# A change to a kernel

A Trainium2 kernel in raw Bass. Each change is traced through the code before it is run; then its result is given, and at the end why.

## The inputs

From the reference program:

~~~python
D_MODEL = 1024
BATCH = 1
SEQ = 512
DEPTH = 1
DEC_BATCH = 8
DEC_SEQ = 1
PAST_LEN = 1024
PAGE_SIZE = 128
SSD_EXPAND = 2
D_INNER = SSD_EXPAND * D_MODEL
SSD_HEAD_DIM = 64
SSD_HEADS = D_INNER // SSD_HEAD_DIM
SSD_GROUPS = 4
SSD_STATE = 128
CONV_W = 4
CONV_DIM = D_INNER + 2 * SSD_GROUPS * SSD_STATE
SSD_CHUNK = 128
DT_MIN = 0.001
DT_MAX = 0.1
N_HEADS = 16
N_KV_HEADS = 4
HEAD_DIM = 64
ATTN_WIDTH = N_HEADS * HEAD_DIM
KV_WIDTH = N_KV_HEADS * HEAD_DIM
IDX_HEADS = 8
IDX_DIM = 64
IDX_SCALE = (IDX_HEADS ** -0.5) * (IDX_DIM ** -0.5)
TOPK_MAX = 256
ROPE_THETA = 10000.0
Q_BLOCK = 128
D_FF = ((8 * D_MODEL // 3 + 255) // 256) * 256
EPS = 1e-6
IN_SIZES = (D_INNER, CONV_DIM, SSD_HEADS, ATTN_WIDTH, KV_WIDTH, KV_WIDTH,
            IDX_HEADS * IDX_DIM, IDX_DIM, IDX_HEADS, D_MODEL, D_MODEL)
N_IN = sum(IN_SIZES)
kernel_name = "hybrid_ssd_dsa_gated_decoder_step"
~~~

The reference program's inputs, by name, type and shape:

~~~text
x_prompt: float32 [1, 512, 1024]
x_sample: float32 [8, 1, 1024]
cache_k: float32 [1, 80, 128, 4, 64]
cache_v: float32 [1, 80, 128, 4, 64]
cache_idx_k: float32 [1, 80, 128, 64]
state_ssm: float32 [1, 8, 32, 64, 128]
state_conv: float32 [1, 8, 3, 3072]
page_table: int32 [8, 8]
g_mix_pre: float32 [1, 1024]
w_in: float32 [1, 1024, 9320]
g_idx_k: float32 [1, 64]
b_idx_k: float32 [1, 64]
conv_w: float32 [1, 4, 3072]
conv_b: float32 [1, 3072]
dt_bias: float32 [1, 32]
a_log: float32 [1, 32]
d_skip: float32 [1, 32]
g_ssd: float32 [1, 2048]
w_ssd_out: float32 [1, 2048, 1024]
w_attn_out: float32 [1, 1024, 1024]
w_o: float32 [1, 1024, 1024]
g_mix_post: float32 [1, 1024]
g_ffn_pre: float32 [1, 1024]
w_gate_up: float32 [1, 1024, 5632]
w_down: float32 [1, 2816, 1024]
g_ffn_post: float32 [1, 1024]
~~~

## The kernel

This version passes the check below. Parts that the changes do not touch are left out, as marked.

~~~python
from contextlib import ExitStack
import concourse.bass as bass
import numpy as np
from concourse import mybir
F32 = mybir.dt.float32
F32R = mybir.dt.float32r
I32 = mybir.dt.int32
ALU = mybir.AluOpType
ACT = mybir.ActivationFunctionType
AX_X = mybir.AxisListType.X
P = 128
D = 1024
TP = 512
NS = 8
T = TP + NS
HB = T // 2
NBLK = TP // P
KD = D // P
PAST, PAGE = 1024, 128
NPG = PAST // PAGE
DI = 2 * D
HS, HDS, GS, NST = 32, 64, 4, 128
RH = HS // GS
CW = 4
CD = DI + 2 * GS * NST
NX = DI // P
NC = CD // P
NH, NKV, HD = 16, 4, 64
AW, KW = NH * HD, NKV * HD
NQ = AW // P
IH, IDM = 8, 64
NI = IH * IDM // P
# ... lines 33 to 36 left out
DFF = ((8 * D // 3 + 255) // 256) * 256
NF = DFF // P
EPS = 1e-6
NEG = -1.0e30
GONE = -3.0e38
C_Z = 0
C_XBC = DI
C_DT = C_XBC + CD
C_Q = C_DT + HS
C_K = C_Q + AW
C_V = C_K + KW
C_QI = C_V + KW
C_KI = C_QI + IH * IDM
C_GA = C_KI + IDM + IH
C_GB = C_GA + D
NMISC = IDM + IH + HS
U_T, U_Q, U_X, U_Z, U_G = 0, 5, 5 + NI + NQ, 5 + NI + NQ + NC, 5 + NI + NQ + NC + NX
U_SO = U_G + 2 * KD
U_AO = U_SO + 2 * KD
U_WO = U_AO + KD
U_GU = U_WO + KD
# ... lines 58 to 60 left out
O_T = KD
# ... lines 62 to 65 left out
O_SO = O_G + 2 * KD
O_AO = O_SO + KD
O_WO = O_AO + KD
O_GU = O_WO + KD
O_DN = O_GU + 2 * NF
L_Y, L_A, L_M, L_F, L_AH = KD, KD + NX, KD + NX + NQ, 2 * KD + NX + NQ, 3 * KD + NX + NQ
N_Y, N_F = KD, KD + NX
Q_O, Q_X, Q_D = KD, 2 * KD, 3 * KD
DN_K = (8, 8, NF - 16)
K_ID, K_ONE, K_UT, K_ROT, K_CAUS = 0, P, 2 * P, 3 * P, 4 * P
# ... lines 76 to 81 left out
K_END = K_DGN + NS
# ... lines 83 to 101 left out
        rows = cos[b * P:(b + 1) * P] if b < 4 else cos[TP:]
        c[:len(rows), K_COSK + 32 * b:K_COSK + 32 * (b + 1)] = rows
        rows = sin[b * P:(b + 1) * P] if b < 4 else sin[TP:]
# ... lines 105 to 109 left out
class Core:
    def __init__(self, nc, ctx):
        base = nc.sbuf_base + (-nc.sbuf_base) % 64
        def at(name, shape, offset, dtype=F32):
            return nc.alloc_sbuf_tensor_at(name, [P] + shape, dtype, offset=base + offset)
# ... lines 115 to 117 left out
        self.cst = at("cst", [K_END], 24576)
        offset = 24576 + 4 * K_END
        def small(name, cols):
            nonlocal offset
            t = at(name, [cols], offset)
            offset += 4 * cols + (-4 * cols) % 32
            return t
        self.prm = small("prm", 168)
        self.bcp = small("bcp", 224)
        self.rst = small("rst", T)
# ... lines 128 to 134 left out
        self.neg_a = small("neg_a", HS)
        self.dcol = small("dcol", NX)
# ... lines 137 to 146 left out
        self.xds = small("xds", NX * NS)
# ... lines 148 to 152 left out
        self.eps = small("eps", 1)
        self.zero = small("zero", 1)
        self.mx = small("mx", 8)
        self.nb = small("nb", 8)
# ... lines 157 to 174 stand in the diff
        self.xtoks = at("xtoks", [D], r2 + 16384)
        self.sq = at("sq", [2, T], r2 + 20480)
# ... lines 177 to 186 stand in the diff
        self.vtok = at("vtok", [5, KW], r5 + 10400)
        self.misc = at("misc", [5, NMISC], r5 + 15520)
# ... lines 189 to 192 left out
        self.csr = at("csr", [CD], r8)
        self.ktok = at("ktok", [5, KW], r8)
# ... lines 195 to 211 left out
        self.pt = at("pt", [4, TP], r8 + 21504)
        self.eqs = at("eqs", [9 * P], r8)
# ... lines 214 to 221 stand in the diff
        self.cbm = at("cbm", [P], r5 + 8320)
        self.btok = at("btok", [P], r5 + 8832)
# ... lines 224 to 226 left out
        self.xdt = at("xdt", [512], r8 + 16512)
# ... lines 228 to 241 left out
        self.yah = at("yah", [NQ, T], r3, F32R)
        self.yal = at("yal", [NQ, T], r4 + 8320, F32R)
        self.mh = at("mh", [KD, T], r8, F32R)
        self.ml = at("ml", [KD, T], r8 + 16640, F32R)
# ... lines 246 to 250 left out
        self.fh = at("fh", [KD, T], r8, F32R)
        self.fl = at("fl", [KD, T], r8 + 16640, F32R)
        self.ah = at("ah", [NF, T], r1, F32R)
        self.al = at("al", [NF, T], r1 + 45760, F32R)
        self.gs = at("gs", [T], r5 + 8320)
        self.up = at("up", [T], r5 + 10400)
        self.dt = at("dt", [KD, T], r8)
        self.dsq = at("dsq", [2, T], r8 + 16640)
        self.yout = at("yout", [10, 4 * P], r8)
        self.ps = ctx.enter_context(nc.psum_tensor("psum", [P, 8, 512], F32))
class Sems:
    def __init__(self, nc, ctx):
        def sem(name):
            return ctx.enter_context(nc.semaphore(name))
        self.acc_made = sem("acc_made")
        self.av_done = sem("av_done")
        self.bcb_in = sem("bcb_in")
        self.blank_made = sem("blank_made")
# ... lines 269 to 276 left out
        self.const_in = sem("const_in")
# ... lines 278 to 286 left out
        self.dve_step = sem("dve_step")
        self.ea_made = sem("ea_made")
        self.eps_made = sem("eps_made")
# ... lines 290 to 300 left out
        self.hd_made = sem("hd_made")
        self.hi_half_made = sem("hi_half_made")
        self.hi_made = sem("hi_made")
        self.hn_made = sem("hn_made")
        self.hst_copied = sem("hst_copied")
# ... lines 306 to 311 stand in the diff
        self.kdup_made = sem("kdup_made")
        self.ki_made = sem("ki_made")
# ... lines 314 to 318 left out
        self.kv_made = sem("kv_made")
# ... lines 320 to 325 left out
        self.lo_half_made = sem("lo_half_made")
# ... lines 327 to 332 left out
        self.out_done = sem("out_done")
# ... lines 334 to 336 left out
        self.prm_copied = sem("prm_copied")
# ... lines 338 to 345 stand in the diff
        self.qsm_made = sem("qsm_made")
# ... lines 347 to 357 left out
        self.sh_made = sem("sh_made")
        self.smask_made = sem("smask_made")
        self.split_done = sem("split_done")
        self.sq_ready = sem("sq_ready")
        self.ss_done = sem("ss_done")
        self.state_in = sem("state_in")
        self.state_out = sem("state_out")
        self.std_made = sem("std_made")
# ... lines 366 to 379 left out
        self.unit_done = sem("unit_done")
# ... lines 381 to 389 left out
        self.wid_made = sem("wid_made")
# ... lines 391 to 396 stand in the diff
        self.y_made = sem("y_made")
        self.yas_made = sem("yas_made")
        self.yd_done = sem("yd_done")
        self.yo_copied = sem("yo_copied")
        self.yo_done = sem("yo_done")
        self.yo_out = sem("yo_out")
        self.yot_done = sem("yot_done")
# ... lines 404 to 415 left out
def program(nc, io):
    with ExitStack() as ctx:
        k, s = Core(nc, ctx), Sems(nc, ctx)
        raw_in, psum_free = (s.raw_in0, s.raw_in1), (s.psum_free0, s.psum_free1)
        page_in, state_in, cb_in = (s.page_in0, s.page_in1), (s.hst_in0, s.hst_in1), (s.cb_in0, s.cb_in1)
        tail_out, g_in = (s.tail_out0, s.tail_out1), (s.g_in0, s.g_in1, s.g_in2, s.g_in3)
        v_in = (s.v_in0, s.v_in1, s.v_in2, s.v_in3, s.v_in4)
        ps, ST, YHT, YL, KP, VP = k.ps, k.ST, k.YHT, k.YL, k.KP, k.VP
        cache_k, cache_v = (io[n].rearrange("l n t g d -> l n t (g d)") for n in ("cache_k", "cache_v"))
        ident = k.cst[:, K_ID:K_ID + P]
        ones = k.cst[:, K_ONE:K_ONE + P]
        rot = k.cst[:, K_ROT:K_ROT + P]
        w_in = io["w_in"][0].rearrange("(k p) n -> p k n", p=P)
        def dram(name, shape):
            return nc.dram_tensor(name, shape, F32, kind="Internal").ap()
# ... lines 431 to 441 left out
        def halves(ap):
            return ap.rearrange("p (a n) -> p a n", a=2)
        def two_banks(bank):
            return ps[:, bank:bank + 2, :].rearrange("p a n -> p (a n)")[:, 0:T]
        page_table = k.pages[0:1, :].bitcast(I32)
        def load_pages(eng, b, dst, cache, sem, parts=(0, 1)):
            for part in parts:
                first, last = part * NPG // 2, cache.shape[1] - 1
                page = [eng.value_load(page_table[0:1, b * NPG + first + j:b * NPG + first + j + 1], min_val=0, max_val=last) for j in range(NPG // 2)]
                for j in range(NPG // 2):
                    eng.dma_start(dst[:, first + j, :], cache[0, bass.ds(page[j], 1)].rearrange("o t d -> t (o d)")).then_inc(sem, 16)
# ... lines 453 to 461 left out
        def _(sp):
            def load(slot, src, cols=P, first=0, nk=KD):
                sp.dma_start(k.raw[:, slot, 0:nk, first:first + cols], src).then_inc(raw_in[slot], 16)
            def unit(u, src, **kw):
                if u >= 2:
                    sp.wait_ge(s.split_done, u - 1)
                load(u % 2, src, **kw)
# ... lines 469 to 471 left out
            def unit_source(u):
# ... lines 473 to 479 left out
                first, u0 = (C_GA, U_G) if u >= U_G else (C_Z, U_Z)
# ... lines 481 to 487 stand in the diff
                (96, 0, io["conv_b"][0].rearrange("(m c) -> m c", c=P)),
                (120, 0, io["g_mix_pre"][0].rearrange("(m c) -> m c", c=P)),
# ... lines 490 to 493 left out
            ):
                sp.dma_start(pr[row:row + src.shape[0], slot, :], src).then_inc(s.const_in, 16)
            for col, n, src in ((0, HS, io["dt_bias"]), (32, HS, io["a_log"]), (64, HS, io["d_skip"]),
# ... lines 497 to 505 stand in the diff
            sp.dma_start(page_table, io["page_table"].rearrange("b g -> (b g)").unsqueeze(0)).then_inc(s.state_in, 16)
            unit(2, w_in[:, :, C_K + P:C_K + 2 * P])
            unit(3, w_in[:, :, C_V:C_V + P])
            sp.dma_start(io["conv_sample"][0, :, 0:CW - 2, :], io["state_conv"][0, :, 1:CW - 1, :]).then_inc(s.out_done, 16)
            for m in (KD - 2, KD - 1):
# ... lines 511 to 522 stand in the diff
                sp.dma_start(io["k_prompt"][0, 0, b * P:(b + 1) * P], kk[:, b]).then_inc(s.out_done, 16)
            sp.dma_start(io["k_sample"][0, :, 0], kk[0:NS, 4]).then_inc(s.out_done, 16)
# ... lines 525 to 528 left out
            sp.dma_start(io["idx_k_prompt"][0, 0].rearrange("(b p) d -> p b d", p=P), k.kln[:, 0:NBLK, 0, :]).then_inc(s.out_done, 16)
            sp.dma_start(io["idx_k_sample"][0, :, 0], k.kln[0:NS, 4, 0, :]).then_inc(s.out_done, 16)
# ... lines 531 to 542 stand in the diff
            sp.dma_start(d_dd, k.wid[0:NS, :]).then_inc(s.bounce_out, 16)
# ... lines 544 to 664 left out
            with sp.Fori(0, KD // 2) as i:
                for j in range(6):
                    k0, nk = sum(DN_K[:j % 3]), DN_K[j % 3]
# ... lines 668 to 674 stand in the diff
                else:
                    sp.dma_start(io["y_sample"][:, 0, cols], k.yout[0:NS, n, :]).then_inc(s.yo_out, 16)
# ... lines 677 to 679 left out
        def _(pool):
            pool.memset(k.zero[:], 0.0).then_inc(s.zero_made, 1)
            pool.wait_ge(s.zero_made, 1)
            def split(slot, arrived, made, used, cols=P, nk=KD):
                pool.wait_ge(raw_in[slot], arrived)
                if used is not None:
                    pool.wait_ge(s.unit_done, used)
                raw, hi, lo = (t[:, slot, 0:nk, 0:cols] for t in (k.raw, k.wh, k.wl))
                pool.tensor_tensor(hi, raw, k.zero[:].unsqueeze(1).to_broadcast([P, nk, cols]), ALU.add).then_inc(s.hi_made, 1)
                pool.wait_ge(s.hi_made, made)
                pool.tensor_tensor(lo, raw, hi.bitcast(F32), ALU.subtract).then_inc(s.split_done, 1)
            def arrived(u):
                return 16 * (u // 2 + 1 + (u % 2 == 0))
            for u in range(5):
                split(u % 2, arrived(u), u + 1, u - 1 if u >= 2 else None, cols=P if u else NMISC)
            def units(u0, n):
                with pool.Fori(0, n // 2) as i:
                    for j in range(2):
                        u = u0 + j
                        split(u % 2, arrived(u) + 16 * i, u + 1 + 2 * i, u - 1 + 2 * i)
# ... lines 700 to 706 stand in the diff
            with pool.Fori(0, KD // 2) as i:
                for j in range(6):
                    u = U_DN + j
                    split(u % 2, arrived(u) + 48 * i, u + 1 + 6 * i, u - 1 + 6 * i, nk=DN_K[j % 3])
        @block.tensor
# ... lines 712 to 740 stand in the diff
                    mm = pe.matmul(ps[:, 5 + h, 0:HB], ones, src[:, m % 2, h * HB:(h + 1) * HB], start=(m == 0), stop=(m == KD - 1))
                mm.then_inc(s.ss_done, 1)
            for m in range(KD):
                if m >= 2:
                    free(m)
                for b in range(NBLK):
                    pe.transpose(ps[:, 2 * (m % 2), b * P:(b + 1) * P], k.xtok[:, b, m * P:(m + 1) * P], ident)
                pe.transpose(ps[:, 2 * (m % 2) + 1, 0:NS], k.xtoks[0:NS, m * P:(m + 1) * P], ident[0:NS, 0:NS]).then_inc(s.xt_done, 1)
# ... lines 749 to 754 stand in the diff
                if u >= 2:
                    pe.wait_ge(s.kv_made, u - 1)
                a = 4 + 2 * (u % 2)
# ... lines 758 to 769 stand in the diff
                pe.wait_ge(psum_free[(O_Q + j) % 2], (O_Q + j) // 2 + i)
                pe.wait_ge(s.split_done, U_Q + j + 1 + 2 * i)
# ... lines 772 to 792 left out
            for g in range(NKV + 1):
                if g >= 2:
                    pe.wait_ge(s.kt_copied, g - 1)
                for b in range(5):
                    rows, bank = (P, 4 + 2 * (g % 2)) if b < 4 else (NS, 5 + 2 * (g % 2))
                    src = (k.kdup[0:rows, b, g] if g < NKV else k.kln[0:rows, b]).rearrange("p c d -> p (c d)")
                    tr = pe.transpose(ps[:, bank, b % 4 * P:b % 4 * P + rows], src, ident[0:rows, 0:rows])
                tr.then_inc(s.kt_done, 1)
            pe.wait_ge(s.kt_copied, NKV + 1)
# ... lines 802 to 812 stand in the diff
                    mm = pe.matmul(ps[:, 6, (b * NPG + 2 * q) * IH:(b * NPG + 2 * q + 2) * IH], k.kit[:, b % 2, q, :], qsi[:, b, :], start=True, stop=True)
# ... lines 814 to 828 left out
            for qb in range(1, NBLK):
                for h in range(IH):
                    if n >= 4:
                        pe.wait_ge(s.rel_made, n - 3)
                    f = 64 * (h % 2)
# ... lines 834 to 841 stand in the diff
                        unit((u0 + j) % 2, o0 + j, xh, xl).then_inc(s.unit_done, 1)
            projections(U_X, O_X, NC, h_hi, h_lo)
            for g in range(NC // 4):
# ... lines 845 to 849 left out
                for q in range(4):
                    tr = pe.transpose(ps[0:CW - 1 + NS, 4 + g % 2, q * P:(q + 1) * P], k.tail[:, 4 * g + q, :], ident)
                tr.then_inc(s.tail_done, 1)
            pe.wait_ge(s.conv_made, NC)
            for g in range(2 * GS):
                tr = pe.transpose(ps[0:NS, 6 + g // 4, g % 4 * P:(g % 4 + 1) * P], k.xbc[:, NX + g, TP:T], ident)
            tr.then_inc(s.tail_done, 1)
            for i in range(NBLK * NKV):
# ... lines 858 to 872 left out
                for r in range(4):
                    pe.wait_ge(s.p_made, 4 * i + r + 1)
                    for t in range(qb + 1):
# ... lines 876 to 883 stand in the diff
                                       start=(t == 0), stop=(t == qb))
                mm.then_inc(s.av_done, 1)
                pe.wait_ge(s.ytok_made, i + 1)
                for q in range(2):
                    tr = pe.transpose(ps[:, 5, q * P:(q + 1) * P], k.yat[:, q * P:(q + 1) * P], ident)
                tr.then_inc(s.yt_done, 1)
            def y_turn(st):
                pe.wait_ge(s.sy_made, st + 1)
                for q in range(4):
                    tr = pe.transpose(ps[:, 6, q * P:(q + 1) * P], k.sy[:, q * P:(q + 1) * P], ident)
# ... lines 894 to 962 left out
            pe.wait_ge(s.msks_made, 1)
# ... lines 964 to 970 stand in the diff
                    if b:
# ... lines 972 to 974 left out
                    for e in range(4):
                        n = 4 * q + e
                        tr = pe.transpose(ps[:, 4 + q, e * P:(e + 1) * P], KP[b % 2][:, n // 2, n % 2 * P:(n % 2 + 1) * P], ident)
# ... lines 978 to 992 left out
            for n in range(2 * KD):
# ... lines 994 to 1018 left out
                    row_values(1)
# ... lines 1020 to 1028 stand in the diff
                    if m >= 1:
                        square_sum(m - 1, src, before)
                square_sum(n - 1, src, before)
# ... lines 1032 to 1044 stand in the diff
                k0 = 0
                for q, nk in enumerate(DN_K):
                    u = U_DN + 3 * m + q
                    pe.wait_ge(s.split_done, u + 1)
# ... lines 1049 to 1059 stand in the diff
                        tr = pe.transpose(ps[0:rows, n % 4, e * P:(e + 1) * P], k.x1[:, 4 * q + e, b * P:b * P + rows], ident)
                    tr.then_inc(s.yot_done, 1)
        @block.scalar
        def _(act):
            def run(out, src, func, scale=1.0, bias=0.0, **kw):
# ... lines 1065 to 1070 stand in the diff
            copy(k.prm[:], ps[:, 4, 0:168]).then_inc(s.prm_copied, 1)
# ... lines 1072 to 1087 stand in the diff
            def by_feature(u):
                o, cols = O_T + u, P if u else NMISC
                act.wait_ge(s.unit_done, u + 1)
                copy(halves(k.kvf[0:cols, u, :]), pair(o)[0:cols]).then_inc(psum_free[o % 2], 1)
            def by_token(u):
                act.wait_ge(s.kv_turned, u + 1)
                a, cols = 4 + 2 * (u % 2), P if u else NMISC
                dst = k.vtok if u >= 3 else k.ktok if u else k.misc
                first = (u - 1) % 2 * P if u else 0
# ... lines 1097 to 1194 left out
            for i in range(NBLK * NKV):
                qb, g = i // NKV, i % NKV
                kq = (qb + 1) * P
# ... lines 1198 to 1211 stand in the diff
                run(halves(k.zst[:]), pair(O_Z + i), ACT.Tanh, scale=0.5).then_inc(s.zt_made, 1)
                act.wait_ge(s.yt_done, i + 1)
# ... lines 1214 to 1311 left out
            with act.Fori(0, NF) as i:
# ... lines 1313 to 1317 left out
                copy(k.ah[:, bass.ds(i, 1), :].rearrange("p o t -> p (o t)"), k.up[:]).then_inc(s.hi_half_made, 1)
            for m in range(KD):
# ... lines 1320 to 1326 stand in the diff
        def _(dve):
            count = [0]
            def step(ins):
                count[0] += 1
                ins.then_inc(s.dve_step, 1)
                dve.wait_ge(s.dve_step, count[0])
            tt, ts, stt = dve.tensor_tensor, dve.tensor_scalar, dve.scalar_tensor_tensor
            dve.memset(k.eps[:], EPS).then_inc(s.eps_made, 1)
            dve.memset(k.sct[:], NEG)
            dve.memset(k.qsi[:], 0.0)
# ... lines 1337 to 1353 stand in the diff
                scaled(0)
# ... lines 1355 to 1361 left out
            dve.wait_ge(s.std_made, 1)
            step(dve.reciprocal(k.rst[:], k.rst[:]))
# ... lines 1364 to 1369 stand in the diff
                step(tt(t1, src(hi), sin, ALU.mult))
# ... lines 1371 to 1447 left out
            rels = k.rels[:].rearrange("p (b g h) -> p b g h", b=NS, g=NPG)
# ... lines 1449 to 1459 left out
            dve.wait_ge(s.cum_made, 1)
# ... lines 1461 to 1466 stand in the diff
                acc = k.sc[:, qb - 1, 0:kq]
                for h in range(IH):
                    w = k.wis[:, qb * IH + h:qb * IH + h + 1]
                    dve.wait_ge(s.rel_made, n + 1)
                    rel = k.rel[:, n % 2, 0:kq]
                    if h == 0:
                        ins = ts(acc, rel, w, None, ALU.mult)
                    else:
                        dve.wait_ge(s.acc_made, n)
                        ins = stt(acc, rel, w, acc, ALU.mult, ALU.add)
# ... lines 1477 to 1530 left out
            for e in range(2):
                es = slice(64 * e, 64 * e + 64)
                dve.tensor_copy(k.dtb[es, :].rearrange("p (j b) -> p j b", b=NS), heads[es, e, 0])
                ins = dve.tensor_copy(k.deb[es, :].rearrange("p (j b) -> p j b", b=NS), heads[es, e, 1])
# ... lines 1535 to 1538 left out
            dve.wait_ge(s.xds_made, 1)
# ... lines 1540 to 1546 stand in the diff
                kq = (qb + 1) * P
                if i >= 1:
                    dve.wait_ge(s.nb_made, i)
                for r in range(4):
# ... lines 1551 to 1553 left out
                    ins = dve.tensor_tensor_reduce(k.sb[:, r, 0:kq], ps[:, 4 + r, 0:kq], masks[qb], 1.0, GONE, ALU.add, ALU.max, k.mx[:, r:r + 1])
# ... lines 1555 to 1557 left out
                ts(k.nb[:, 0:4], k.mx[:, 0:4], -SM_SCALE, None, ALU.mult).then_inc(s.nb_made, 1)
# ... lines 1559 to 1567 stand in the diff
                dve.wait_ge(s.av_done, i + 1)
                if i >= 1:
                    dve.wait_ge(s.yt_done, i)
                tt(k.yat[:].rearrange("p (r d) -> p r d", r=4), ps[:, 4, 0:4 * HD].rearrange("p (r d) -> p r d", r=4),
                   k.ri[:, 0:4].unsqueeze(2).to_broadcast([P, 4, HD]), ALU.mult).then_inc(s.ytok_made, 1)
# ... lines 1573 to 1596 stand in the diff
            tt(xs_s, by_tile(k.ysq), by_tile(k.ysm), ALU.add).then_inc(s.ysm_made, 1)
# ... lines 1598 to 1769 left out
    arrays, io = {}, {}
# ... lines 1771 to 1773 left out
        io[name] = nc.dram_tensor("in_" + name, a.shape, mybir.dt.from_np(a.dtype), kind="ExternalInput").ap()
    for name, shape in OUTPUTS:
        io[name] = nc.dram_tensor("out_" + name, shape, F32, kind="ExternalOutput").ap()
# ... lines 1777 to 1779 left out
~~~

## The check

Each version is built for the chip and then run in the instruction-level simulator with its race detector on. The run must end, and the outputs must be finite and agree with the reference within bounds. A version can fail by a data race, a semaphore race, a deadlock, NaN or inf, wrong values, a read of memory that it has not written, or a refusal by the build. The simulator fills memory that was never written with NaN and refuses most reads of bytes that still belong to an earlier tile. The race detector takes semaphore waits and drains, with what follows from them, as order. Queue order serves between TensorE's matmuls and transposes, except in the row-tile case below; on another engine it does not order a compute instruction's write after an earlier compute instruction's read, whatever the distance. It also counts as data races, when nothing orders them, two engines on one PSUM bank and 32-partition quadrant, reads included; two matmuls from different row tiles of one tiling mode into one bank and quadrant; and two Pool instructions in which different Q7 cores both read or both write the same 16 partitions, the cores being counted from each operand's start partition. A wait on an engine's compute instruction covers its earlier compute instructions. Most reads of SBUF or PSUM bytes last written under another tensor's name are refused, padding included.

## Change 1, to the kernel above

~~~diff
--- before.py
+++ after.py
@@ -157,18 +157,18 @@
         self.sm = small("sm", 8)
         self.ri = small("ri", 8)
         self.cumt = small("cumt", P)
-        self.lns = small("lns", 64)
+        self.rss = at("rss", [32], offset)
+        self.lns = small("lns", 32)
         self.pages = small("pages", 64)
         self.mxb = small("mxb", P)
         self.rsb = small("rsb", P)
-        self.rss = small("rss", 32)
         r1 = offset + (-offset) % 64
         r2 = r1 + 33280
         r3 = r2 + 33280
         r5 = r3 + 16640
         r4 = r5 + 22720
         r8 = r4 + 24960
-        assert r8 + 33280 <= nc.sbuf_usable_end - base
+        assert r8 + 33792 <= nc.sbuf_usable_end - base
         self.hh = at("hh", [KD, T], r1, F32R)
         self.hl = at("hl", [KD, T], r1 + 16640, F32R)
         self.xtok = at("xtok", [NBLK, D], r2)
@@ -177,10 +177,10 @@
         self.tmp = at("tmp", [2, T], r2 + 24640)
         self.xT = at("xT", [KD, T], r3)
         self.kvf = at("kvf", [5, T], r2)
-        self.ipg = at("ipg", [2, NPG, IDM], r2)
-        self.kit = at("kit", [2, NPG // 2, P], r2 + 4096)
-        self.rel = at("rel", [2, TP], r2 + 8192)
-        self.rels = at("rels", [NS * NPG * IH], r2 + 12288)
+        self.ipg = at("ipg", [NS, NPG, IDM], r2 + 10400)
+        self.kit = at("kit", [2, NPG // 2, P], r2 + 6144)
+        self.rel = at("rel", [2, TP], r2)
+        self.rels = at("rels", [NS * NPG * IH], r2 + 4096)
         self.xbc = at("xbc", [NC, T], r2)
         self.ktd = at("ktd", [NKV, T], r5)
         self.kid = at("kid", [T], r5 + 8320)
@@ -214,8 +214,7 @@
         self.runs = at("runs", [9 * P], r8 + 21504)
         self.bcb = at("bcb", [2 * GS * P], r4)
         self.ST = (at("state0", [8, P], r4 + 4096), at("state1", [8, P], r8 + 8192))
-        self.junk = at("junk", [P], r5 + 8320)
-        self.prods = at("prods", [7, P], r8 + 29696)
+        self.prods = at("prods", [8, P], r8 + 29696)
         self.yat = at("yat", [4 * HD], r5 + 8832)
         self.zst = at("zst", [T], r5 + 15520)
         self.ddb = at("ddb", [NS * 2 * HS], r5 + 15520)
@@ -306,6 +305,7 @@
         self.hst_done = sem("hst_done")
         self.hst_in0 = sem("hst_in0")
         self.hst_in1 = sem("hst_in1")
+        self.idx_in = sem("idx_in")
         self.ipg_copied = sem("ipg_copied")
         self.ipg_done = sem("ipg_done")
         self.isc_done = sem("isc_done")
@@ -338,8 +338,7 @@
         self.prm_done = sem("prm_done")
         self.psum_free0 = sem("psum_free0")
         self.psum_free1 = sem("psum_free1")
-        self.pt_copied_a = sem("pt_copied_a")
-        self.pt_copied_v = sem("pt_copied_v")
+        self.pt_copied = sem("pt_copied")
         self.pt_done = sem("pt_done")
         self.q_made = sem("q_made")
         self.qsi_made = sem("qsi_made")
@@ -391,6 +390,7 @@
         self.x1_made = sem("x1_made")
         self.xT_out = sem("xT_out")
         self.x_in = sem("x_in")
+        self.xb_made = sem("xb_made")
         self.xds_made = sem("xds_made")
         self.xt_done = sem("xt_done")
         self.xw_made = sem("xw_made")
@@ -481,7 +481,11 @@
                 return w_in[:, :, first + (u - u0) * P:first + (u - u0 + 1) * P]
             def tile_out(o):
                 sp.wait_ge(psum_free[o % 2], o // 2 + 1)
-            sp.dma_start(k.cst[:], io["constants"]).then_inc(s.const_in, 16)
+            sp.dma_start(k.cst[:, 0:K_UT], io["constants"][:, 0:K_UT]).then_inc(s.x_in, 16)
+            for b in range(NBLK):
+                sp.dma_start(k.xtok[:, b, :], io["x_prompt"][0, b * P:(b + 1) * P, :]).then_inc(s.x_in, 16)
+            sp.dma_start(k.xtoks[0:NS, :], io["x_sample"][:, 0, :]).then_inc(s.x_in, 16)
+            sp.dma_start(k.cst[:, K_UT:], io["constants"][:, K_UT:]).then_inc(s.const_in, 16)
             pr = k.tmp[:, :, 0:P]
             for row, slot, src in (
                 (0, 0, io["conv_w"][0].rearrange("j (m c) -> (j m) c", c=P)),
@@ -497,9 +501,6 @@
                                 (96, IDM, io["g_idx_k"]), (160, IDM, io["b_idx_k"])):
                 sp.dma_start(k.bcp[:, col:col + n], src.to_broadcast([P, n])).then_inc(s.const_in, 16)
             sp.dma_start(k.csr[0:NS * (CW - 1), :], io["state_conv"][0].rearrange("b j c -> (b j) c")).then_inc(s.state_in, 16)
-            for b in range(NBLK):
-                sp.dma_start(k.xtok[:, b, :], io["x_prompt"][0, b * P:(b + 1) * P, :]).then_inc(s.x_in, 16)
-            sp.dma_start(k.xtoks[0:NS, :], io["x_sample"][:, 0, :]).then_inc(s.x_in, 16)
             load(0, w_in[:, :, C_KI:C_KI + IDM + IH], cols=IDM + IH)
             load(0, w_in[:, :, C_DT:C_DT + HS], cols=HS, first=IDM + IH)
             unit(1, w_in[:, :, C_K:C_K + P])
@@ -511,12 +512,14 @@
                 tile_out(O_X0 + m)
             sp.dma_start(d_xT, k.xT[:]).then_inc(s.xT_out, 16)
             unit(4, w_in[:, :, C_V + P:C_V + 2 * P])
-            for m in range(NI):
-                unit(U_Q + m, w_in[:, :, C_QI + m * P:C_QI + (m + 1) * P])
-            with sp.Fori(0, NQ // 2) as i:
-                for j in range(2):
-                    sp.wait_ge(s.split_done, U_Q + NI + j - 1 + 2 * i)
-                    load((U_Q + NI + j) % 2, w_in[:, :, bass.ds(C_Q + j * P + 2 * P * i, P)])
+            sp.wait_ge(s.state_in, 32)
+            sp.wait_ge(s.lo_half_made, KD)
+            parts = [(b, part) for b in range(NS) for part in range(2)]
+            for m in range(NI + NQ):
+                first = C_QI + m * P if m < NI else C_Q + (m - NI) * P
+                unit(U_Q + m, w_in[:, :, first:first + P])
+                for b, part in parts[m * len(parts) // (NI + NQ):(m + 1) * len(parts) // (NI + NQ)]:
+                    load_pages(sp, b, k.ipg[:, b], io["cache_idx_k"], s.idx_in, parts=(part,))
             sp.wait_ge(s.kdup_made, 1)
             kk = k.kdup[:, :, :, 0, :]
             for b in range(NBLK):
@@ -531,12 +534,6 @@
             early_outs = 10 * 16
             unit(U_X, w_in[:, :, C_XBC:C_XBC + P])
             unit(U_X + 1, w_in[:, :, C_XBC + P:C_XBC + 2 * P])
-            sp.wait_ge(s.state_in, 32)
-            sp.wait_ge(s.kv_made, 5)
-            for b in range(NS):
-                if b >= 2:
-                    sp.wait_ge(s.ipg_done, b - 1)
-                load_pages(sp, b, k.ipg[:, b % 2], io["cache_idx_k"], page_in[b % 2])
             sp.wait_ge(s.sct_copied, 1)
             sp.dma_start(d_ss, k.mxb[0:72, :]).then_inc(s.bounce_out, 16)
             sp.wait_ge(s.sdd_made, 1)
@@ -668,7 +665,7 @@
                     sp.wait_ge(s.split_done, U_DN + j - 1 + 6 * i)
                     load((U_DN + j) % 2, w_dn[:, k0:k0 + nk, bass.ds(P * (j // 3) + 2 * P * i, P)], nk=nk)
             for n in range(10):
-                b, cols = n // 2, slice(4 * P * (n % 2), 4 * P * (n % 2 + 1))
+                b, cols = n % 5, slice(4 * P * (n // 5), 4 * P * (n // 5 + 1))
                 sp.wait_ge(s.yo_copied, n + 1)
                 if b < NBLK:
                     sp.dma_start(io["y_prompt"][0, b * P:(b + 1) * P, cols], k.yout[:, n, :]).then_inc(s.yo_out, 16)
@@ -700,7 +697,22 @@
             units(U_Q, U_X + 2 - U_Q)
             units(U_X + 2, NC - 2)
             units(U_Z, 2)
-            units(U_Z + 2, NBLK * NKV)
+            for i in range(NBLK * NKV):
+                b, hf = i // 2, i % 2
+                pool.wait_ge(s.bcb_in, 16 * (b + 1))
+                if i == 0:
+                    pool.wait_ge(s.xds_made, 1)
+                else:
+                    pool.wait_ge(s.sh_made, i)
+                xdt = k.xds[:].rearrange("p (j b) -> p j b", b=NS)[:, 8 * hf:8 * hf + 8, b:b + 1].rearrange("p (g q) o -> p g (q o)", g=2)
+                pool.tensor_tensor(k.prods[:].rearrange("p (g q) n -> p g q n", g=2), xdt.unsqueeze(3).to_broadcast([P, 2, 4, NST]),
+                                   k.bcb[:, 2 * hf * P:(2 * hf + 2) * P].rearrange("p (g n) -> p g n", g=2).unsqueeze(2).to_broadcast([P, 2, 4, NST]),
+                                   ALU.mult).then_inc(s.xb_made, 1)
+                u = U_Z + 2 + i
+                split(u % 2, arrived(u), u + 1, u - 1)
+                pool.wait_ge(s.xb_made, i + 1)
+                pool.wait_ge(s.hd_made, i + 1)
+                pool.tensor_tensor(ST[i % 2][:], ST[i % 2][:], k.prods[:], ALU.add).then_inc(s.hn_made, 1)
             units(U_G + 2, 2 * KD)
             units(U_SO + 2, 2 * KD + KD)
             units(U_WO + 2, KD - 2 + 2 * NF)
@@ -712,29 +724,19 @@
         def _(pe):
             def free(o, i=0):
                 pe.wait_ge(psum_free[o % 2], o // 2 + i)
-            def mm3(out, ah, al, bh, bl, n, first=True, last=True):
+            def mm3(out, ah, al, bh, bl, n, first=True, last=True, ready=None):
                 for q, (a, b) in enumerate(((ah, bh), (ah, bl), (al, bh))):
                     for t in range(n):
+                        if ready is not None and q < 2:
+                            pe.wait_ge((s.hi_half_made, s.lo_half_made)[q], ready + t + 1)
                         mm = pe.matmul(out, a(t), b(t), start=first and q == 0 and t == 0, stop=last and q == 2 and t == n - 1)
                 return mm
-            def unit(slot, o, xh, xl, n=KD, k0=0, hs=(0, 1), first=True, last=True, cols=P):
+            def unit(slot, o, xh, xl, n=KD, k0=0, hs=(0, 1), first=True, last=True, cols=P, ready=None):
                 for h in hs:
                     mm = mm3(ps[0:cols, 2 * (o % 2) + h, 0:HB], lambda t: k.wh[:, slot, t, 0:cols], lambda t: k.wl[:, slot, t, 0:cols],
-                             lambda t: xh(k0 + t)[:, h * HB:(h + 1) * HB], lambda t: xl(k0 + t)[:, h * HB:(h + 1) * HB], n, first, last)
+                             lambda t: xh(k0 + t)[:, h * HB:(h + 1) * HB], lambda t: xl(k0 + t)[:, h * HB:(h + 1) * HB], n, first, last, ready if h == hs[0] else None)
                 return mm
-            pe.wait_ge(s.const_in, 13 * 16)
-            pr = k.tmp[:, :, 0:P]
-            pe.transpose(ps[:, 4, 0:P], pr[:, 0, :], ident)
-            pe.transpose(ps[:, 4, P:P + 40], pr[0:40, 1, :], ident[0:40, 0:40]).then_inc(s.prm_done, 1)
-            pe.wait_ge(s.state_in, 32)
-            rows = NS * (CW - 1)
-            for m in range(NC):
-                if m == 20:
-                    pe.wait_ge(s.prm_copied, 1)
-                out = ps[:, 7, m * rows:(m + 1) * rows] if m < 20 else ps[:, 4, (m - 20) * rows:(m - 19) * rows]
-                tr = pe.transpose(out, k.csr[0:rows, m * P:(m + 1) * P], ident[0:rows, 0:rows])
-            tr.then_inc(s.prm_done, 1)
-            pe.wait_ge(s.x_in, 16 * 5)
+            pe.wait_ge(s.x_in, 16 * 6)
             def square_sum(m, src, before=0):
                 pe.wait_ge(s.sq_ready, before + m + 1)
                 for h in range(2):
@@ -749,6 +751,18 @@
                 if m >= 1:
                     square_sum(m - 1, k.sq)
             square_sum(KD - 1, k.sq)
+            pe.wait_ge(s.const_in, 13 * 16)
+            pr = k.tmp[:, :, 0:P]
+            pe.transpose(ps[:, 4, 0:P], pr[:, 0, :], ident)
+            pe.transpose(ps[:, 4, P:P + 40], pr[0:40, 1, :], ident[0:40, 0:40]).then_inc(s.prm_done, 1)
+            pe.wait_ge(s.state_in, 32)
+            rows = NS * (CW - 1)
+            for m in range(NC):
+                if m == 20:
+                    pe.wait_ge(s.prm_copied, 1)
+                out = ps[:, 7, m * rows:(m + 1) * rows] if m < 20 else ps[:, 4, (m - 20) * rows:(m - 19) * rows]
+                tr = pe.transpose(out, k.csr[0:rows, m * P:(m + 1) * P], ident[0:rows, 0:rows])
+            tr.then_inc(s.prm_done, 1)
             def turn(u):
                 cols = P if u else NMISC
                 pe.wait_ge(psum_free[(O_T + u) % 2], (O_T + u) // 2 + 1)
@@ -758,12 +772,11 @@
                 for b in range(NBLK):
                     pe.transpose(ps[:, a, b * P:b * P + cols], k.kvf[0:cols, u, b * P:(b + 1) * P], ident[0:cols, 0:cols])
                 pe.transpose(ps[0:NS, a + 1, 0:cols], k.kvf[0:cols, u, TP:T], ident[0:cols, 0:cols]).then_inc(s.kv_turned, 1)
-            pe.wait_ge(s.lo_half_made, KD)
             pe.wait_ge(s.prm_copied, 2)
             for u in range(5):
                 free(O_T + u)
                 pe.wait_ge(s.split_done, u + 1)
-                unit(u % 2, O_T + u, h_hi, h_lo, cols=P if u else NMISC).then_inc(s.unit_done, 1)
+                unit(u % 2, O_T + u, h_hi, h_lo, cols=P if u else NMISC, ready=None if u else 0).then_inc(s.unit_done, 1)
                 if u >= 1:
                     turn(u - 1)
             def query_unit(j, i):
@@ -802,11 +815,12 @@
             pe.wait_ge(s.qsi_made, 1)
             qsi = k.qsi[:].rearrange("p (b n) -> p b n", b=NS)
             for b in range(NS):
-                pe.wait_ge(page_in[b % 2], 16 * NPG * (b // 2 + 1))
+                if b == 0:
+                    pe.wait_ge(s.idx_in, 16 * NPG * NS)
                 if b >= 2:
                     pe.wait_ge(s.ipg_copied, b - 1)
                 for q in range(NPG // 2):
-                    tr = pe.transpose(ps[:, 4 + b % 2, q * P:(q + 1) * P], k.ipg[:, b % 2, 2 * q:2 * q + 2, :].rearrange("p g d -> p (g d)"), ident)
+                    tr = pe.transpose(ps[:, 4 + b % 2, q * P:(q + 1) * P], k.ipg[:, b, 2 * q:2 * q + 2, :].rearrange("p g d -> p (g d)"), ident)
                 tr.then_inc(s.ipg_done, 1)
                 pe.wait_ge(s.ipg_copied, b + 1)
                 for q in range(NPG // 2):
@@ -834,8 +848,13 @@
                     pe.matmul(ps[:, 4 + n % 4, 0:(qb + 1) * P], k.qall[f:f + 64, h // 2, qb * P:(qb + 1) * P], k.kid[f:f + 64, 0:(qb + 1) * P],
                               start=True, stop=True).then_inc(s.isc_done, 1)
                     n += 1
-            def projections(u0, o0, n, xh, xl):
-                with pe.Fori(0, n // 2) as i:
+            def projections(u0, o0, n, xh, xl, ready=None):
+                if ready is not None:
+                    for j in range(2):
+                        free(o0 + j)
+                        pe.wait_ge(s.split_done, u0 + j + 1)
+                        unit((u0 + j) % 2, o0 + j, xh, xl, ready=None if j else ready).then_inc(s.unit_done, 1)
+                with pe.Fori(0 if ready is None else 1, n // 2) as i:
                     for j in range(2):
                         pe.wait_ge(psum_free[(o0 + j) % 2], (o0 + j) // 2 + i)
                         pe.wait_ge(s.split_done, u0 + j + 1 + 2 * i)
@@ -876,8 +895,7 @@
                         tr = pe.transpose(ps[:, 4 + r, t * P:(t + 1) * P], k.sb[:, r, t * P:(t + 1) * P], ident)
                     tr.then_inc(s.pt_done, 1)
                 unit(u % 2, o, h_hi, h_lo, hs=(1,)).then_inc(s.unit_done, 1)
-                pe.wait_ge(s.pt_copied_a, 2 * (i + 1))
-                pe.wait_ge(s.pt_copied_v, 2 * (i + 1))
+                pe.wait_ge(s.pt_copied, 4 * (i + 1))
                 for r in range(4):
                     for t in range(qb + 1):
                         mm = pe.matmul(ps[:, 4, r * HD:(r + 1) * HD], k.pt[:, r, t * P:(t + 1) * P], k.vtok[:, t, g * HD:(g + 1) * HD],
@@ -964,7 +982,7 @@
             qsm = k.qsm[:].rearrange("p (a b h) -> p a b h", a=2, b=NS)
             pr = k.lg[:].rearrange("p (b e h) -> p b e h", b=NS, h=NH)
             def row_keys(b):
-                pe.wait_ge(page_in[b % 2], 16 * NPG * (NS // 2 + b // 2 + 1))
+                pe.wait_ge(page_in[b % 2], 16 * NPG * (b // 2 + 1))
                 if b == 0:
                     pe.wait_ge(s.gstd_made, GS + 1)
                 for q in range(4):
@@ -1020,9 +1038,7 @@
                 if n >= NS + 3:
                     row_values(n - NS - 1)
             row_values(NS - 1)
-            pe.wait_ge(s.lo_half_made, L_A + NQ)
-            projections(U_AO, O_AO, KD, lambda t: k.yah[:, t, :], lambda t: k.yal[:, t, :])
-            pe.wait_ge(s.lo_half_made, L_M + KD)
+            projections(U_AO, O_AO, KD, lambda t: k.yah[:, t, :], lambda t: k.yal[:, t, :], ready=L_A)
             def project_and_square(n, units, src, before):
                 for m in range(n):
                     units(m)
@@ -1032,13 +1048,12 @@
             def wo_tile(m):
                 free(O_WO + m)
                 pe.wait_ge(s.split_done, U_WO + m + 1)
-                unit((U_WO + m) % 2, O_WO + m, lambda t: k.mh[:, t, :], lambda t: k.ml[:, t, :]).then_inc(s.unit_done, 1)
+                unit((U_WO + m) % 2, O_WO + m, lambda t: k.mh[:, t, :], lambda t: k.ml[:, t, :], ready=None if m else L_M).then_inc(s.unit_done, 1)
             project_and_square(KD, wo_tile, k.osq, Q_O)
             pe.wait_ge(s.std_made, 2)
             for m in range(KD):
                 square_sum(m, k.osq2, Q_X)
-            pe.wait_ge(s.lo_half_made, L_F + KD)
-            projections(U_GU, O_GU, 2 * NF, lambda t: k.fh[:, t, :], lambda t: k.fl[:, t, :])
+            projections(U_GU, O_GU, 2 * NF, lambda t: k.fh[:, t, :], lambda t: k.fl[:, t, :], ready=L_F)
             pe.wait_ge(s.lo_half_made, L_AH + NF)
             def dn_tile(m):
                 free(O_DN + m)
@@ -1049,11 +1064,10 @@
                     unit(u % 2, O_DN + m, lambda t: k.ah[:, t, :], lambda t: k.al[:, t, :], n=nk, k0=k0, first=(q == 0), last=(q == 2)).then_inc(s.unit_done, 1)
                     k0 += nk
             project_and_square(KD, dn_tile, k.dsq, Q_D)
-            pe.wait_ge(s.y_made, KD)
-            for b in range(5):
-                rows = P if b < 4 else NS
-                for q in range(2):
-                    n = 2 * b + q
+            for q in range(2):
+                pe.wait_ge(s.y_made, 4 * (q + 1))
+                for b in range(5):
+                    rows, n = P if b < NBLK else NS, 5 * q + b
                     if n >= 4:
                         pe.wait_ge(s.yo_copied, n - 3)
                     for e in range(4):
@@ -1065,6 +1079,12 @@
                 return act.activation(out, src, func, bias=bias, scale=scale, **kw)
             def copy(out, src):
                 return act.activation(out, src, ACT.Copy)
+            for m in range(KD):
+                act.wait_ge(s.xt_done, m + 1)
+                copy(k.xT[:, m, :], two_banks(2 * (m % 2))).then_inc(psum_free[m % 2], 1)
+            act.wait_ge(s.ss_done, KD)
+            act.wait_ge(s.eps_made, 1)
+            run(halves(k.rst[:]), ps[:, 5:7, 0:HB], ACT.Sqrt, scale=1.0 / D, bias=k.eps[:]).then_inc(s.std_made, 1)
             act.wait_ge(s.const_in, 13 * 16)
             run(k.neg_a[:], k.bcp[:, 32:64], ACT.Exp).then_inc(s.ea_made, 1)
             act.wait_ge(s.prm_done, 1)
@@ -1072,16 +1092,6 @@
             act.wait_ge(s.prm_done, 2)
             copy(k.stT[:, 0:20, :].rearrange("p m r -> p (m r)"), ps[:, 7, 0:480])
             copy(k.stT[:, 20:24, :].rearrange("p m r -> p (m r)"), ps[:, 4, 0:96]).then_inc(s.prm_copied, 1)
-            for m in range(KD):
-                act.wait_ge(s.xt_done, m + 1)
-                copy(k.xT[:, m, :], two_banks(2 * (m % 2))).then_inc(psum_free[m % 2], 1)
-                if m >= 2:
-                    act.wait_ge(s.ss_done, m - 1)
-                act.wait_ge(psum_free[m % 2], m // 2 + 1)
-                run(k.sq[:, m % 2, :], k.xT[:, m, :], ACT.Square).then_inc(s.sq_ready, 1)
-            act.wait_ge(s.ss_done, KD)
-            act.wait_ge(s.eps_made, 1)
-            run(halves(k.rst[:]), ps[:, 5:7, 0:HB], ACT.Sqrt, scale=1.0 / D, bias=k.eps[:]).then_inc(s.std_made, 1)
             for m in range(KD):
                 act.wait_ge(s.tmp_made, m + 1)
                 copy(k.hh[:, m, :], k.tmp[:, m % 2, :]).then_inc(s.hi_half_made, 1)
@@ -1198,14 +1208,14 @@
                 act.wait_ge(s.nb_made, i + 1)
                 for r in range(4):
                     run(k.sb[:, r, 0:kq], k.sb[:, r, 0:kq], ACT.Exp, scale=SM_SCALE, bias=k.nb[:, r:r + 1], accum_out=k.sm[:, r:r + 1]).then_inc(s.p_made, 1)
+                for r in range(4):
+                    act.wait_ge(s.pt_done, 4 * i + r + 1)
+                    copy(k.pt[:, r, 0:kq], ps[:, 4 + r, 0:kq]).then_inc(s.pt_copied, 1)
                 act.wait_ge(state_in[i % 2], 16 * (i // 2 + 1))
                 for q in range(8):
                     j = 8 * (i % 2) + q
                     ins = run(ST[i % 2][:, q, :], ST[i % 2][:, q, :], ACT.Copy, scale=k.deb[:, j * NS + i // 2:j * NS + i // 2 + 1])
                 ins.then_inc(s.hd_made, 1)
-                for r in range(2):
-                    act.wait_ge(s.pt_done, 4 * i + r + 1)
-                    copy(k.pt[:, r, 0:kq], ps[:, 4 + r, 0:kq]).then_inc(s.pt_copied_a, 1)
                 act.wait_ge(s.unit_done, U_Z + i + 1)
                 if i >= 1:
                     act.wait_ge(s.z_out, 16 * i)
@@ -1320,7 +1330,7 @@
                 out_squares(m, O_DN + m, U_DN + 3 * (m + 1), k.dt, k.dsq, Q_D)
             root(Q_D + KD)
             for n in range(10):
-                rows = P if n < 8 else NS
+                rows = P if n % 5 < NBLK else NS
                 act.wait_ge(s.yot_done, n + 1)
                 copy(k.yout[0:rows, n, :], ps[0:rows, n % 4, :]).then_inc(s.yo_copied, 1)
         @block.vector
@@ -1337,17 +1347,11 @@
             dve.memset(k.qsm[:], 0.0)
             dve.memset(k.mx[:], 0.0).then_inc(s.rot_free, 1)
             dve.memset(k.nb[:], 0.0).then_inc(s.q_made, 1)
-            dve.wait_ge(s.prm_done, 2)
-            for t in (k.ktok, k.vtok, k.misc):
-                ins = dve.memset(t[:, 4, :], 0.0)
-            ins.then_inc(s.blank_made, 1)
-            dve.wait_ge(s.const_in, 13 * 16)
-            skips = k.bcp[:, 64:96].rearrange("p (j e) -> p j e", e=2)
-            for e in range(2):
-                ins = dve.tensor_copy(k.dcol[64 * e:64 * e + 64, :], skips[64 * e:64 * e + 64, :, e])
-            step(ins)
-            dve.wait_ge(s.ea_made, 1)
-            step(ts(k.neg_a[:], k.neg_a[:], -1.0, None, ALU.mult))
+            for m in range(KD):
+                dve.wait_ge(psum_free[m % 2], m // 2 + 1)
+                if m >= 2:
+                    dve.wait_ge(s.ss_done, m - 1)
+                tt(k.sq[:, m % 2, :], k.xT[:, m, :], k.xT[:, m, :], ALU.mult).then_inc(s.sq_ready, 1)
             def norm_split(n, src, gain, rstd, tmp, hi, lo, tmp_made, hi_made, lo_made, n0=0):
                 def scaled(m):
                     stt(tmp[:, m % 2, :], src(m), gain(m), rstd, ALU.mult, ALU.mult).then_inc(tmp_made, 1)
@@ -1364,6 +1368,17 @@
             dve.wait_ge(s.prm_copied, 1)
             norm_split(KD, lambda m: k.xT[:, m, :], lambda m: k.prm[:, 120 + m:121 + m], k.rst[:], k.tmp,
                        lambda m: k.hh[:, m, :], lambda m: k.hl[:, m, :], s.tmp_made, s.hi_half_made, s.lo_half_made)
+            dve.wait_ge(s.prm_done, 2)
+            for t in (k.ktok, k.vtok, k.misc):
+                ins = dve.memset(t[:, 4, :], 0.0)
+            ins.then_inc(s.blank_made, 1)
+            dve.wait_ge(s.const_in, 13 * 16)
+            skips = k.bcp[:, 64:96].rearrange("p (j e) -> p j e", e=2)
+            for e in range(2):
+                ins = dve.tensor_copy(k.dcol[64 * e:64 * e + 64, :], skips[64 * e:64 * e + 64, :, e])
+            step(ins)
+            dve.wait_ge(s.ea_made, 1)
+            step(ts(k.neg_a[:], k.neg_a[:], -1.0, None, ALU.mult))
             def rope(src, out, cos, sin, t0, t1):
                 lo, hi = slice(0, 32), slice(32, 64)
                 tt(t0, src(lo), cos, ALU.mult)
@@ -1461,6 +1476,7 @@
             tt(k.wdec[:], ps[:, 4, P:2 * P], k.cum[:], ALU.subtract).then_inc(s.tot_made, 1)
             dve.wait_ge(s.ew_made, 1)
             step(tt(k.wdec[:], k.wdec[:], k.dts[:, 0:P], ALU.mult))
+            dve.wait_ge(s.out_done, 10 * 16)
             n = 0
             for qb in range(1, NBLK):
                 kq = (qb + 1) * P
@@ -1540,7 +1556,6 @@
             dve.wait_ge(s.bounce_in, 2 * 16)
             dve.wait_ge(s.bounce_out, 4 * 16)
             step(dve.tensor_copy(k.wks[0:NS, :], k.scs[0:NS, :]))
-            JUNK = [k.junk[:]] + [k.prods[:, q, :] for q in range(7)]
             masks = [k.cst[:, K_CAUS:K_CAUS + P], k.mask[:, 0:256], k.mask[:, 256:640], k.mask[:, 640:1152]]
             for i in range(NBLK * NKV):
                 qb, g = i // NKV, i % NKV
@@ -1559,9 +1574,7 @@
                 for q in range(2):
                     step(dve.max(k.m8[0:NS, 24:32], k.wks[0:NS, :]))
                     step(dve.match_replace(k.wks[0:NS, :], k.m8[0:NS, 24:32], k.wks[0:NS, :], GONE))
-                for r in (2, 3):
-                    dve.wait_ge(s.pt_done, 4 * i + r + 1)
-                    dve.tensor_copy(k.pt[:, r, 0:kq], ps[:, 4 + r, 0:kq]).then_inc(s.pt_copied_v, 1)
+                dve.wait_ge(s.pt_done, 4 * i + 4)
                 if i >= 1:
                     dve.wait_ge(s.ytok_made, i)
                 step(dve.reciprocal(k.ri[:, 0:4], k.sm[:, 0:4]))
@@ -1573,24 +1586,15 @@
                 dve.wait_ge(s.zt_made, i + 1)
                 stt(halves(k.zst[:]), halves(k.zst[:]), 1.0, pair(O_Z + i), ALU.add, ALU.mult).then_inc(psum_free[(O_Z + i) % 2], 1)
                 b, hf = i // 2, i % 2
-                dve.wait_ge(s.bcb_in, 16 * (b + 1))
-                dve.wait_ge(s.hd_made, i + 1)
-                for q in range(8):
-                    j = 8 * hf + q
-                    gg = j // 4
-                    ins = stt(ST[i % 2][:, q, :], k.bcb[:, gg * P:(gg + 1) * P], k.xds[:, j * NS + b:j * NS + b + 1], ST[i % 2][:, q, :], ALU.mult, ALU.add)
-                ins.then_inc(s.hn_made, 1)
                 dve.wait_ge(s.hn_made, i + 1)
-                if i >= 1:
-                    dve.wait_ge(s.sh_made, i)
                 for q in range(8):
                     j = 8 * hf + q
                     gg = GS + j // 4
-                    ins = dve.tensor_tensor_reduce(JUNK[q], ST[i % 2][:, q, :], k.bcb[:, gg * P:(gg + 1) * P], 1.0, 0.0, ALU.mult, ALU.add,
+                    ins = dve.tensor_tensor_reduce(k.prods[:, q, :], ST[i % 2][:, q, :], k.bcb[:, gg * P:(gg + 1) * P], 1.0, 0.0, ALU.mult, ALU.add,
                                                    k.ysm[:, j * NS + b:j * NS + b + 1])
                 ins.then_inc(s.sh_made, 1)
             assert NBLK * NKV * 2 * 8 == TOPK_S
-            dve.wait_ge(s.pt_copied_a, 2 * NBLK * NKV)
+            dve.wait_ge(s.pt_copied, 4 * NBLK * NKV)
             dve.wait_ge(s.sh_made, NBLK * NKV)
             taken(NS, k.scs[0:NS, :], k.m8[0:NS, 31:32], k.wks[0:NS, :], k.eqs[0:NS, :], k.runs[0:NS, :], k.thr[0:NS, 4:5], TOPK_S).then_inc(s.smask_made, 1)
             step(tt(by_tile(k.ysq), xs_s, k.dcol[:].unsqueeze(2).to_broadcast([P, NX, NS]), ALU.mult))
~~~

### Trace

1. Hunks in order.
   - Layout: `rss` shares an offset with the shortened `lns`. `ipg`, `kit`, `rel` and `rels` move inside r2. `junk` goes and `prods` becomes [8,P].
   - Semaphores: `idx_in`, `xb_made` and `pt_copied` are new.
   - SP: x loads come first, the constants are split, index pages are loaded between units 5..16, and the output order becomes `n % 5`, `n // 5`.
   - Pool: a loop of 16 trips holds the product, the split and the state add.
   - PE: parameter transposes move later, `ready` waits replace whole waits, `idx_in` is waited on, and y transposes run per half after `s.y_made, 4 * (q + 1)`.
   - ACT: xT copies come first, it copies all four `pt` rows, and its final rows follow `n % 5`.
   - DVE: it makes the squares, blanks and dcol come later, an `out_done` wait is added, and the state update leaves.

2. Start. Does PE see ident and ones? `x_in` counts 1+4+1 = 6 DMAs and PE waits 16*6. `const_in` still has 13, since the first constant part counts on `x_in`. DVE square m waits `psum_free[m % 2], m // 2 + 1`: m=0 needs 1, m=7 needs 4, each given by ACT's copy of xT[m]. Slot reuse at m=2 waits `ss_done` 1, and at m=7 waits 6. Both are correct.

3. Parameter path. `pr` lies in tmp. PE transposes it, ACT copies bank 4 (`prm_copied` 1), and DVE waits for that before `norm_split` writes tmp. PE's m==20 transposes reuse bank 4 after the same count. ACT's Sqrt reads banks 5 and 6, while PE writes 7 and 4. No bank is shared.

4. Index pages. ipg is 8*8*64*4 = 16384 bytes, from r2+10400 to r2+26784, over xtok, xtoks, sq and part of tmp. kvf ends at r2+10400. SP waits `lo_half_made, KD`, which follows the last tmp read, the PE reads of sq (through std) and the xtok transposes. Parts: m=0 gets parts[0:1], m=2 gets parts[2:4], m=11 gets parts[14:16], all 16 in total. That is 64 DMAs, or 1024, and PE waits 16*8*8 = 1024, the full total. The Trainium skill (DMA) says only the full count means that all data landed, and only the full count is used. The key waits restart at `b // 2 + 1`, matching the removed index loads.

5. kit is r2+6144..10240, rels is 4096..6144 and rel is 0..4096, so all three lie in old kvf bytes. kvf's readers are PE turns, and both `ipg_done` and `isc_done` are later PE instructions, which cover them. The order of the first xbc write after the rel reads is in left-out lines.

6. `dve.wait_ge(s.out_done, 10 * 16)`: the ten early outputs need kdup and token data made earlier on DVE, so no printed cycle arises.

7. `ready`. q=0 waits hi t+1, q=1 waits lo t+1, and q=2 reuses hi. For `L_A` the first pair is unrolled and `Fori(1, ...)` continues with i=1: free (o0+j)//2+1 and split u0+j+3. That is consistent. Whether `hi_half_made` counts every family up to L_A, L_M and L_F stands in left-out lines.

8. Pool loop. For i=0, b=0 and hf=0, bcb groups 0,1 are used; for i=5, b=2 and hf=1, groups 2,3 and j 8..15, as the old `gg = j // 4`. Operands have three free dims, 2, 4, 128, in SBUF, legal for GpSimd. The product is ordered by `xb_made`. Rewriting prods at i waits `sh_made, i`, after DVE's outputs and, through `hn_made`, after Pool's read. The last trip, i=15, splits U_Z+17 = U_G+1, and `units(U_G + 2, ...)` follows.

9. Cycle in that loop? The split at i waits `unit_done` U_Z+i+1, which PE gives in trip i. `hd_made` i+1 needs ACT after `pt_done`, and DVE needs `zt_made` i+1. None of these needs split U_Z+2+i. SP's order in this stretch is left out. prods ends at r8+33792, as the assert says. The space total cannot be formed.

10. pt. ACT copies r=0..3 after `pt_done` 4i+r+1, and PE waits `pt_copied` 4(i+1) before writing bank 4. ACT's next pt write follows a `pt_done` issued after the earlier AV matmuls. DVE's reciprocal waits `pt_done` 4i+4, behind every `p_made`. This closes.

11. Final outputs. Numbering: n=4 is q=0, b=4 (8 rows); n=5 is q=1, b=0. SP, PE and ACT agree. PE for n=0..4 waits only `y_made` 4, which covers x1 tiles 0..3. What do the destinations overlay? `self.yout = at("yout", [10, 4 * P], r8)` and `self.dt = at("dt", [KD, T], r8)` start at one address. yout row n is 2048n..2048n+2048, and dt tile m is 2080m..2080m+2080.

12. n=0 to n=3 write up to 8192, inside dt tiles 0..3, whose reads `y_made` 4 covers. n=4 writes 8192..10240 on partitions 0..7. dt tile 4 is 8320..10400, on all partitions, so 1920 bytes per partition overlap. Tile 4 is the source of the y tile counted by `y_made` 5.

13. Is there a wait between them? ACT's copy for n=4 waits `yot_done` 5. PE issued that transpose after `y_made` 4 and `yo_copied` 1. `y_made` 5 is awaited only as part of 8, from n=5 on. Formerly `pe.wait_ge(s.y_made, KD)` stood before every output and covered every dt read. DVE's y loop is left out. Only a loop that reads dt[4] before its fourth `y_made` increment would close the gap; a tile-by-tile loop leaves it open.

14. Weighing. The counts, the Pool hand-off and the index pages close where printed. The open place is ACT's yout row 4 against DVE's read of dt tile 4, ordered by nothing printed. Values would probably be right in time, but the race detector goes by order, so a data race is the forecast. The residual doubt is the unseen DVE loop, which might read one tile ahead.

Verdict before the run: it fails with a data race (chance of passing: 36 in 100).

### Result

The version failed with a data race.

~~~text
RaceCondition: Single-core race (core 0)
WRITE(yout_191) without proper synchronization with prior op READ(dt_189) which is DVE instruction #1464, but this WRITE is only synchronized with DVE instructions through #1462.
Prior Instruction I-14540 : DVE TensorTensor wait:S[dve_step]>=214 out=[dt.float32@x1_181_set+2080:[[4160, 128], [1, 520]]] in=[dt.float32@x1_181_set+2080:[[4160, 128], [1, 520]], dt.float32@dt_189_set+2080:[[4160, 128], [1, 520]]] op=AluOpType.add  update:S[y_made]++1
Current Instruction I-12197 : ACT Activation wait:S[yot_done]>=5 out=[dt.float32@yout_191_set+2048:[[5120, 8], [1, 512]]] in=[dt.float32@psum_set:[[4096, 8], [1, 512]], 0, 1, 0] func=ActivationFunctionType.Copy  update:S[yo_copied]++1
~~~

## Trying a fix

Steps 12 and 13 found this. DVE #1464, the `y_made` add, reads `dt` at element 2080 = 4 * 520, tile 4; ACT writes `yout` at 2048 = 4 * 512, row 4, ordered only through #1462. ACT's row 4 must wait for the fifth `y_made`.

~~~diff
--- before.py
+++ after.py
@@ -1332,4 +1332,6 @@
             for n in range(10):
                 rows = P if n % 5 < NBLK else NS
+                if n == 4:
+                    act.wait_ge(s.y_made, 5)
                 act.wait_ge(s.yot_done, n + 1)
                 copy(k.yout[0:rows, n, :], ps[0:rows, n % 4, :]).then_inc(s.yo_copied, 1)
~~~

The fifth `y_made` comes with the reported add, so row 4 is ordered behind its read. Rows 0 to 3 end at byte 8192, before tile 4, and later rows follow `y_made` 8. Increments 6 to 8 should follow the fifth through `dve_step`, so a semaphore race is unlikely. A deadlock would need DVE's left-out y loop to wait for an output copy, also unlikely. Little after this point can hide a second fault. Chance of passing: 90 in 100.

The patched version passed the check.

The run confirms that holding row 4's copy for the fifth `y_made` clears the race without a semaphore race or deadlock; the patched version was not run on a chip. It cures the fault. It gives up only the overlap of that copy, and its store, with DVE's work on tile 4 up to and including that add. The forecast's remarks on `dve_step` and on DVE's y loop guess at left-out lines. The change's hunks were not tested alone.

## Why change 1 failed

The rule is that a write needs a chain of waits or drains from another engine's earlier read of the same bytes; engine timing is no such chain. It comes from the check's race detector, which takes waits and drains as order. Before the change, `pe.wait_ge(s.y_made, KD)` stood ahead of every output transpose, so all reads of `dt` were finished before `yout` was written. The Trainium skill (architecture overview) calls unsynchronised access to the same memory a real hazard, since engines run in parallel. Whether the bytes are corrupted on a chip was not tried and depends on timing.

The trace in hindsight. The forecast was right, and steps 11 to 13 decided it. The message settles step 13's doubt about the left-out DVE loop: the tile 4 read comes with its own `y_made` increment, not ahead of the fourth. Steps 5, 7, 9 and 13 leaned on left-out lines. Step 6 is partly false: the `conv_sample` copy, which also counts on `out_done`, goes from `state_conv` in DRAM and needs nothing made on DVE, and the makers of the other early outputs were taken partly on trust; the pass shows that its wait causes no deadlock. The patched version keeps the Pool loop, the index page loads and the split waits, so the simulator accepts them together.

To carry over. When one wait for all tiles is split into waits per half, compare in bytes each early write with the source tiles not yet read in any buffer that shares its address. Four rows of 2048 bytes fit inside four tiles of 2080 bytes, but the first half writes five rows, and the fifth row reaches the fifth tile while the wait covers only four.
